# A change to a kernel

A Trainium2 kernel in Tile for eight cores. Each change is traced through the code before it is run; then its result is given, and at the end why.

## The reference

~~~python
import math
import jax, jax.numpy as jnp
from jax import lax
import numpy as np
D_MODEL = 1024
BATCH = 1
SEQ = 1024
DEPTH = 1
RWKV_HEAD = 64
D_RWKV = D_MODEL // 2
N_RWKV_HEADS = D_RWKV // RWKV_HEAD
DECAY_LORA = 64
AAA_LORA = 64
GATE_LORA = 160
LN_X_EPS = 64e-5
D_CONV = D_MODEL // 2
CONV_WIDTH = 3
N_MEM = 256
N_XHEADS = 4
XHEAD_DIM = D_MODEL // N_XHEADS
D_FF = 4 * D_MODEL
RMS_EPS = 1e-6
SPLITS = (D_RWKV, D_RWKV, D_RWKV, DECAY_LORA, AAA_LORA, GATE_LORA,
          D_CONV, D_CONV, D_CONV,
          D_MODEL, D_MODEL)
D_IN = sum(SPLITS)
RWKV_COLS = 3 * D_RWKV + DECAY_LORA + AAA_LORA + GATE_LORA
kernel_name = "hybrid_rwkv7_shortconv_xattn_block"
def rms_norm(x, g):
    xf = x.astype(jnp.float32)
    y = xf * lax.rsqrt(jnp.mean(xf * xf, axis=-1, keepdims=True) + RMS_EPS)
    return (y * g.astype(jnp.float32)).astype(x.dtype)
def token_shift(p):
    return jnp.pad(p[:, :-1], ((0, 0), (1, 0), (0, 0)))
def wkv7_scan(r, w, k, v, a, b):
    bsz, _, h, n = r.shape
    def step(state, inp):
        r_t, w_t, k_t, v_t, a_t, b_t = inp
        sa = jnp.einsum("bhvk,bhk->bhv", state, a_t)
        state = (state * w_t[:, :, None, :]
                 + sa[..., None] * b_t[:, :, None, :]
                 + v_t[..., None] * k_t[:, :, None, :])
        return state, jnp.einsum("bhvk,bhk->bhv", state, r_t)
    xs = tuple(jnp.moveaxis(t, 1, 0) for t in (r, w, k, v, a, b))
    s0 = jnp.zeros((bsz, h, n, n), jnp.float32)
    _, ys = lax.scan(step, s0, xs)
    return jnp.moveaxis(ys, 0, 1)
def rwkv7_branch(r, k, v, wd, ad, gd, w0, w_lora_w, a0, w_lora_a, w_lora_g,
                 k_k, k_a, r_k, ln_x_w, ln_x_b):
    bsz, s, _ = r.shape
    f32 = jnp.float32
    log_w = -jax.nn.softplus(-(w0 + jnp.tanh(wd) @ w_lora_w)) - 0.5
    decay = jnp.exp(-jnp.exp(log_w.astype(f32)))
    a = jax.nn.sigmoid(a0 + ad @ w_lora_a)
    g = jax.nn.sigmoid(gd) @ w_lora_g
    def heads(t):
        return t.reshape(bsz, s, N_RWKV_HEADS, RWKV_HEAD).astype(f32)
    kk = heads(k * k_k)
    kk = kk / jnp.maximum(jnp.sqrt(jnp.sum(kk * kk, axis=-1, keepdims=True)), 1e-12)
    k = k * (1.0 + (a - 1.0) * k_a)
    rh, kh, vh, ah, wh = heads(r), heads(k), heads(v), heads(a), heads(decay)
    y = wkv7_scan(rh, wh, kh, vh, -kk, kk * ah)
    mu = jnp.mean(y, axis=-1, keepdims=True)
    var = jnp.mean(jnp.square(y - mu), axis=-1, keepdims=True)
    y = (y - mu) * lax.rsqrt(var + LN_X_EPS)
    y = y.reshape(bsz, s, D_RWKV) * ln_x_w.astype(f32) + ln_x_b.astype(f32)
    bonus = jnp.sum(rh * kh * r_k.astype(f32), axis=-1, keepdims=True) * vh
    y = y + bonus.reshape(bsz, s, D_RWKV)
    return y.astype(r.dtype) * g
def short_conv_branch(bg, cg, xc, conv_w):
    u = cg * xc
    y = lax.conv_general_dilated(
        u, conv_w.astype(u.dtype), window_strides=(1,),
        padding=[(CONV_WIDTH - 1, 0)],
        dimension_numbers=("NWC", "WIO", "NWC"),
        feature_group_count=D_CONV)
    return bg * y
def memory_cross_attention(h, mem_n, w_q, w_kv, w_xo):
    bsz, s, _ = h.shape
    n_mem = mem_n.shape[1]
    q = (h @ w_q).reshape(bsz, s, N_XHEADS, XHEAD_DIM)
    k, v = jnp.split(mem_n @ w_kv, 2, axis=-1)
    k = k.reshape(bsz, n_mem, N_XHEADS, XHEAD_DIM)
    v = v.reshape(bsz, n_mem, N_XHEADS, XHEAD_DIM)
    scores = jnp.einsum("bshd,bmhd->bhsm", q, k).astype(jnp.float32) / math.sqrt(XHEAD_DIM)
    probs = jax.nn.softmax(scores, axis=-1).astype(v.dtype)
    o = jnp.einsum("bhsm,bmhd->bshd", probs, v).reshape(bsz, s, D_MODEL)
    return o @ w_xo
def setup_float32(seed: int = 0) -> dict:
    key = jax.random.key(0)
    ks = jax.random.split(key, 32)
    it = iter(range(32))
    f32 = jnp.float32
    L = DEPTH
    def nrm(shape, scale):
        return scale * jax.random.normal(ks[next(it)], shape, f32)
    def gain(shape):
        return 1.0 + 0.05 * jax.random.normal(ks[next(it)], shape, f32)
    return {
        "x": nrm((BATCH, SEQ, D_MODEL), 1.0),
        "mem": nrm((BATCH, N_MEM, D_MODEL), 1.0),
        "norm_mix": gain((L, D_MODEL)),
        "w_in": nrm((L, D_MODEL, D_IN), D_MODEL ** -0.5),
        "b_gate": nrm((L, 2 * D_MODEL), 0.01),
        "mu_shift": jax.random.uniform(ks[next(it)], (L, RWKV_COLS), f32),
        "w0": jax.random.uniform(ks[next(it)], (L, D_RWKV), f32, -6.0, -1.0),
        "w_lora_w": nrm((L, DECAY_LORA, D_RWKV), 0.1 * DECAY_LORA ** -0.5),
        "a0": nrm((L, D_RWKV), 0.1),
        "w_lora_a": nrm((L, AAA_LORA, D_RWKV), AAA_LORA ** -0.5),
        "w_lora_g": nrm((L, GATE_LORA, D_RWKV), GATE_LORA ** -0.5),
        "k_k": 0.85 + nrm((L, D_RWKV), 0.05),
        "k_a": gain((L, D_RWKV)),
        "r_k": nrm((L, N_RWKV_HEADS, RWKV_HEAD), 0.1),
        "ln_x_w": gain((L, D_RWKV)),
        "ln_x_b": nrm((L, D_RWKV), 0.01),
        "conv_w": nrm((L, CONV_WIDTH, 1, D_CONV), CONV_WIDTH ** -0.5),
        "w_proj_a": nrm((L, D_RWKV, D_MODEL), D_RWKV ** -0.5),
        "w_proj_b": nrm((L, D_CONV, D_MODEL), D_CONV ** -0.5),
        "w_out_mix": nrm((L, D_MODEL, D_MODEL), D_MODEL ** -0.5),
        "norm_xattn": gain((L, D_MODEL)),
        "norm_mem": gain((L, D_MODEL)),
        "w_q": nrm((L, D_MODEL, D_MODEL), D_MODEL ** -0.5),
        "w_kv": nrm((L, D_MODEL, 2 * D_MODEL), D_MODEL ** -0.5),
        "w_xo": nrm((L, D_MODEL, D_MODEL), D_MODEL ** -0.5),
        "norm_mlp": gain((L, D_MODEL)),
        "w_up": nrm((L, D_MODEL, D_FF), D_MODEL ** -0.5),
        "w_down": nrm((L, D_FF, D_MODEL), D_FF ** -0.5),
        "norm_final": gain((D_MODEL,)),
    }
def reference_float32(x, mem, norm_mix, w_in, b_gate, mu_shift, w0, w_lora_w, a0, w_lora_a,
              w_lora_g, k_k, k_a, r_k, ln_x_w, ln_x_b, conv_w, w_proj_a, w_proj_b,
              w_out_mix, norm_xattn, norm_mem, w_q, w_kv, w_xo, norm_mlp, w_up,
              w_down, norm_final):
    offsets = np.cumsum(SPLITS)[:-1].tolist()
    for i in range(DEPTH):
        h = rms_norm(x, norm_mix[i])
        p = h @ w_in[i]
        p_rw = p[..., :RWKV_COLS]
        p_rw = p_rw + (token_shift(p_rw) - p_rw) * mu_shift[i]
        p = jnp.concatenate([p_rw, p[..., RWKV_COLS:]], axis=-1)
        r, k, v, wd, ad, gd, cb, cc, cx, ga, gb = jnp.split(p, offsets, axis=-1)
        out_a = rwkv7_branch(r, k, v, wd, ad, gd, w0[i], w_lora_w[i], a0[i], w_lora_a[i],
                             w_lora_g[i], k_k[i], k_a[i], r_k[i], ln_x_w[i], ln_x_b[i])
        out_b = short_conv_branch(cb, cc, cx, conv_w[i])
        bg_a, bg_b = jnp.split(b_gate[i], 2)
        merged = (jax.nn.sigmoid(ga + bg_a) * (out_a @ w_proj_a[i])
                  + jax.nn.sigmoid(gb + bg_b) * (out_b @ w_proj_b[i]))
        x = x + merged @ w_out_mix[i]
        mem_n = rms_norm(mem, norm_mem[i])
        x = x + memory_cross_attention(rms_norm(x, norm_xattn[i]), mem_n,
                                       w_q[i], w_kv[i], w_xo[i])
        hm = rms_norm(x, norm_mlp[i])
        x = x + jnp.square(jax.nn.relu(hm @ w_up[i])) @ w_down[i]
    return rms_norm(x, norm_final)
_drawn_inputs = setup_float32
def setup_float32(seed=0):
    import zlib
    import numpy as np
    out = dict(_drawn_inputs(seed))
    spreads = {}
    factors = {'b_gate': 8.0,
     'w_lora_w': 8.0,
     'a0': 6.042,
     'k_k': 4.264,
     'k_a': 4.005,
     'ln_x_w': 4.198,
     'ln_x_b': 8.0,
     'norm_xattn': 8.0,
     'norm_mem': 7.587,
     'norm_mlp': 6.105}
    for name, (base, spread) in spreads.items():
        noise = np.random.default_rng([zlib.crc32(name.encode()), seed]).standard_normal(out[name].shape)
        drawn = base * np.exp(spread * noise) if base else spread * noise
        out[name] = __import__('jax').numpy.asarray(drawn.astype(out[name].dtype))
    for name, factor in factors.items():
        out[name] = (out[name] * factor).astype(out[name].dtype)
    return out
def setup_inputs():
    return {k: jnp.asarray(v).astype(jnp.bfloat16) for k, v in setup_float32(0).items()}
def reference(**inputs):
    out = reference_float32(**{k: v.astype(jnp.float32) for k, v in inputs.items()})
    return jax.tree.map(lambda v: v.astype(jnp.bfloat16), out)
~~~

## The kernel

This version passes the check below. Parts that the changes do not touch are left out, as marked.

~~~python
import math
import numpy as np
import ml_dtypes
import concourse.bass as bass
from concourse import mybir
from concourse.kernels.custom_comms.mesh import tile_mesh_allgather_device
BF = mybir.dt.bfloat16
F32 = mybir.dt.float32
F32R = mybir.dt.float32r
H = mybir.dt.float16
AF = mybir.ActivationFunctionType
OP = mybir.AluOpType
AX = mybir.AxisListType
GROUPS = [list(range(8))]
# ... lines 15 to 21 stand in the diff
    return {}
def _consts():
    s = np.arange(P)[:, None]
    t = np.arange(P)[None, :]
    blk = (s // 64 == t // 64).astype(np.float32)
    parts = [
        np.eye(P),
        blk,
        np.eye(P) - blk / 64.0,
        blk / 64.0,
# ... lines 32 to 39 stand in the diff
    V, S, G, T, SP = nc.vector, nc.scalar, nc.gpsimd, nc.tensor, nc.sync
    out = outs[0]
    cnp = _consts()
    ctab = nc.inline_tensor(cnp, name="ctab")
    ptab = nc.inline_tensor(np.array([[0, 0]] + [[1, 1]] * 7, np.float32).reshape(8, 2, 1), name="ptab")
    pid_sp = SP.partition_id()
    pid_v = V.partition_id()
    def dbg(name, ap):
        if DBG_ON:
            shp = list(ap.shape)
# ... lines 50 to 56 stand in the diff
            return ppb.tile(shape, dt, name="pf", tag="pf")
        DTS = {BF: 2, H: 2, F32: 4, F32R: 4}
        def sb(name, shape, dt=H, **kw):
            return kp.tile(shape, dt, name=name, **kw)
        def a1(name, dt=H, n=P):
            return kp.tile([P, 4, n], dt, name=name, tag="a1", bufs=24)
        def a2(name, shape=None, dt=F32):
            return kp.tile(shape or [P, 4, P], dt, name=name, tag="a2", bufs=A2)
        def f4(name, shape, dt):
            return kp.tile(shape, dt, name=name, tag="f4", bufs=4)
        def after(inst, prev):
            tc.add_manual_dep(inst.ins, prev.ins.name, mybir.DependencyInfo(mybir.DependencyClass.NoSync, mybir.DependencyReason.DATA), reason="issue order")
        xr = sb("xr", [P, 1024], BF)
        SP.dma_start(out=xr[:], in_=ins["x"][0, bass.ds(pid_sp * 128, 128), :])
        xh = sb("xh", [2, 1024], BF, tag="hn", bufs=2)
        SP.dma_start(out=xh[:], in_=ins["x"][0, bass.ds(((pid_sp + 7) & 7) * 128 + 126, 2), :])
        flag = sb("flag", [2, 1], F32)
        SP.dma_start(out=flag[:], in_=ptab[bass.ds(pid_sp, 1), :, :].rearrange("a p f -> (a p) f"))
        cst = sb("cst", [P, cnp.shape[1]])
        S.dma_start(out=cst[:, 0:128], in_=ctab[:, 0:128])
        warm = sb("warm", [1, 1], F32)
        V.memset(warm[:], 0.0)
        S.activation(warm[:], warm[:], AF.Exp)
        ident = cst[:, 0:128]
        blk1 = cst[:, 128:256]
        cent = cst[:, 256:384]
# ... lines 83 to 90 stand in the diff
                    src = ins[n][0].rearrange("(c h) n -> c (h n)", h=2)
                elif n == "conv_w":
                    src = ins[n][0].rearrange("k o (c p) -> (k o c) p", p=P)
                elif n == "mu":
                    src = ins["mu_shift"][0, 0:1792].rearrange("(c p) -> c p", p=P)
                elif n == "mu2":
# ... lines 97 to 103 stand in the diff
        prB = sb("prB", [64, P], BF)
        lw = sb("lw", [P, 512], BF)
        lg = sb("lg", [P, 2, 512], BF)
        win = ins["w_in"][0].rearrange("(k p) n -> p k n", p=P)
        hist = []
        def wdma(dst, src):
            d = SP.dma_start(out=dst, in_=src)
            if len(hist) >= NOUT:
                tc.add_manual_dep(d.ins, hist[-NOUT].ins.name, mybir.DependencyInfo(mybir.DependencyClass.Sync, mybir.DependencyReason.DATA), reason="dma queue depth")
            hist.append(d)
        def wload(src, shape):
            t = kp.tile(shape, BF, name="wb", tag="wb", bufs=NRING)
            hlf = shape[1] // 2
            wdma(t[:, 0:hlf, :], src[:, 0:hlf, :])
            wdma(t[:, hlf:, :], src[:, hlf:, :])
            return t
        w_lo = sb("wlo", [P, 8, 288], BF)
        wdma(w_lo[:], win[:, :, 1536:1824])
        SP.dma_start(out=lw[0:64, :], in_=ins["w_lora_w"][0])
# ... lines 123 to 132 stand in the diff
        memt = [mem2[:, 0, :], mem2[:, 1, :]]
        wkv = ins["w_kv"][0].rearrange("(k p) n -> p k n", p=P)
        w_kv = kp.tile([P, 8, 256], BF, name="wb", tag="wb", bufs=NRING)
        wdma(w_kv[:, :, 0:128], wkv[:, :, bass.ds(pid_sp * 128, 128)])
        wdma(w_kv[:, :, 128:256], wkv[:, :, bass.ds(pid_sp * 128 + 1024, 128)])
        w_kvk = w_kv[:, :, 0:128]
        w_kvv = w_kv[:, :, 128:256]
        w_cc = wload(win[:, :, 1824 + 512:1824 + 1024], [P, 8, 512])
        w_cx = wload(win[:, :, 1824 + 1024:1824 + 1536], [P, 8, 512])
# ... lines 142 to 144 left out
        w_pb = wload(ins["w_proj_b"][0].rearrange("(k p) n -> p k n", p=P), [P, 4, 1024])
        w_pa = wload(ins["w_proj_a"][0].rearrange("(k p) n -> p k n", p=P), [P, 4, 1024])
        def wload2(nm):
            v = ins[nm][0].rearrange("(k p) n -> p k n", p=P)
            return [wload(v[:, :, 512 * i:512 * (i + 1)], [P, 8, 512]) for i in range(2)]
        w_o = wload2("w_out_mix")
        w_q = wload2("w_q")
        w_x = wload2("w_xo")
# ... lines 153 to 159 stand in the diff
        V.tensor_copy(identr[:], ident)
        pps = ps([P, 39], BF)
        T.transpose(pps[:], prA[:], identb[0:39, 0:39])
        prm = sb("prm", [P, 39], F32)
        V.tensor_copy(prm[:], pps[:])
        hprm = sb("hprm", [P, 16], F32)
        V.tensor_scalar(out=hprm[:], in0=prm[:, 23:39], scalar1=0.5, scalar2=None, op0=OP.mult)
        omu = sb("omu", [P, 15], F32)
# ... lines 168 to 182 stand in the diff
        def bc(ap, n):
# ... lines 184 to 190 stand in the diff
            sbb = sb(name + "_sb", [rows, 1], F32)
            i1 = S.activation(ja[0:rows, :], x[:, 0:512], AF.Square, scale=1.0 / 32, accum_out=sa[:])
            i2 = V.scalar_tensor_tensor(out=jb[0:rows, :], in0=x[:, 512:1024], scalar=1.0 / 1024, in1=x[:, 512:1024], op0=OP.mult, op1=OP.mult, accum_out=sbb[:])
            if order:
# ... lines 195 to 205 stand in the diff
            rs = rms_rows(x, name, order=order)
            hn = kp.tile([P, 1024], H, name=name + "_hn", tag="hn", bufs=2)
            pa = pool([P, 4, P], H)
            pb = pool([P, 4, P], H)
            S.activation(hn[:, 0:384], x[:, 0:384], AF.Copy, scale=rs[:])
            V.tensor_scalar(out=hn[:, 384:1024], in0=x[:, 384:1024], scalar1=rs[:], scalar2=None, op0=OP.mult)
            for k in (4, 5, 6, 7, 3, 0, 1, 2):
                T.transpose((pa if k < 4 else pb)[:, k % 4, :], hn[:, k * 128:(k + 1) * 128], ident)
            V.tensor_tensor(out=dst[:, 4:8, doff:doff + P], in0=pb[:], in1=bc(gcol[:, 4:8], P), op=OP.mult)
            for k in range(2):
                S.activation(dst[:, k, doff:doff + P], pa[:, k, :], AF.Copy, scale=gcol[:, k:k + 1])
# ... lines 217 to 225 stand in the diff
        V.tensor_tensor(out=hT[:, :, 0:2], in0=phh[:], in1=bc(gmix, 2), op=OP.mult)
        def proj_tile(w, c0, mucol, dst):
            p = ps([P, 130])
            for k in range(8):
                T.matmul(p[:], w[:, k, c0:c0 + 128], hT[:, k, :], start=(k == 0), stop=(k == 7))
            q = sb("mq", [P, P], F32, tag="mq", bufs=3)
            S.activation(q[:], p[:, 1:129], AF.Copy, scale=mu[:, mucol:mucol + 1])
            V.scalar_tensor_tensor(out=dst, in0=p[:, 2:130], scalar=omu[:, mucol:mucol + 1], in1=q[:], op0=OP.mult, op1=OP.add)
# ... lines 234 to 238 left out
        for hp in range(4):
            T.matmul(pw[:, hp, :], lw[0:64, hp * 128:(hp + 1) * 128], wdad[0:64, :], start=True, stop=True)
        for hp in range(4):
            T.matmul(pa_[:, hp, :], lw[64:128, hp * 128:(hp + 1) * 128], wdad[64:128, :], start=True, stop=True)
        thw = a2("thw")
        tha = a1("tha")
        for hp in range(4):
            S.activation(thw[:, hp, :], pw[:, hp, :], AF.Tanh, scale=0.5, bias=hw0[:, hp:hp + 1])
        for hp in range(4):
            S.activation(tha[:, hp, :], pa_[:, hp, :], AF.Tanh, scale=0.5, bias=ha0[:, hp:hp + 1])
# ... lines 249 to 258 stand in the diff
                T.matmul(pn[:, 2 * hp:2 * hp + 2], sq[:, hp, :], red.rearrange("p (a b) -> p a b", b=64)[:, :, 0], start=True, stop=True)
            n8 = sb(name + "_n8", [P, 8], F32)
            V.tensor_scalar(out=n8[:], in0=pn[:], scalar1=cval, scalar2=None, op0=op)
            r8 = sb(name + "_r8", [P, 8], F32R)
            ri = G.tensor_tensor(out=r8[:], in0=n8[:], in1=mh[:], op=OP.pow)
            pe = ps([P, 4, P])
            for hh in range(8):
                par, hp = hh // 4, hh % 4
                T.matmul(pe[par * 64:par * 64 + 64, hp, :], r8[:, 2 * hp + par:2 * hp + par + 1].to_broadcast([P, 64]), identr[:], start=True, stop=True)
            return pe, ri
        pkn, kn_i = head_rsqrt(ksq, blk1, OP.max, 1e-24, "kn")
        c05 = 0.5 * math.exp(-0.5)
        lgw = a2("lgw")
        V.tensor_scalar(out=lgw[:], in0=thw[:], scalar1=-c05, scalar2=-c05, op0=OP.mult, op1=OP.add)
        gs = a2("gs")
        V.tensor_tensor_scan(out=gs[:].rearrange("p a b -> p (a b)"), data0=rst[:].rearrange("p a b -> p (a b)"), data1=lgw[:].rearrange("p a b -> p (a b)"), initial=0.0, op0=OP.mult, op1=OP.add)
# ... lines 275 to 277 left out
        V.tensor_tensor(out=gx[:, :, 1:129], in0=gs[:], in1=bc(gm[:], P), op=OP.subtract)
        V.tensor_scalar(out=gx[:, :, 0], in0=gm[:], scalar1=-1.0, scalar2=None, op0=OP.mult)
        e1 = sb("e1", [P, 4, 129], F32)
# ... lines 281 to 296 stand in the diff
                p = ps([P, 4, P])
                r0 = par * 64
                for hp in range(4):
                    T.matmul(p[:, hp, :], lh[r0:r0 + 64, hp, :], rh[r0:r0 + 64, hp, :], start=True, stop=True)
                V.tensor_tensor(out=o[:, par * 4:par * 4 + 4, :], in0=p[:], in1=mask.unsqueeze(1).to_broadcast([P, 4, P]), op=OP.mult)
            return o
        LT = amat(bb, ab, mstr, "LT")
        Xs = [[None, None], [None, None]]
        for g in range(2):
            x0t = a1("x0t")
            V.tensor_tensor(out=x0t[:], in0=LT[:, g * 4:g * 4 + 4, :], in1=mlev[0].unsqueeze(1).to_broadcast([P, 4, P]), op=OP.mult)
            V.tensor_tensor(out=x0t[:], in0=x0t[:], in1=ident.unsqueeze(1).to_broadcast([P, 4, P]), op=OP.add)
            p = ps([P, 4, P], H)
            for i in range(4):
                T.transpose(p[:, i, :], x0t[:, i, :], ident)
# ... lines 312 to 344 stand in the diff
        t32v = t32[:].rearrange("p a b -> p (a b)").rearrange("p (h n) -> p h n", h=8)
        for j in range(2):
            lo, hi = slice(j * 64, j * 64 + 32), slice(j * 64 + 32, j * 64 + 64)
            p = ps([P, 8, 32])
            for hh in range(8):
                T.matmul(p[hi, hh, :], LT[lo, hh, hi], X8[lo, hh, lo], start=True, stop=True)
# ... lines 351 to 376 left out
        kf = a1("kf")
        for hp in range(4):
            G.tensor_scalar(out=kf[:, hp, :], in0=tha[:, hp, :], scalar1=hka[:, hp:hp + 1], scalar2=ohka[:, hp:hp + 1], op0=OP.mult, op1=OP.add)
# ... lines 380 to 390 stand in the diff
        S.copy(vc[:], pv[:])
        def tmaj(src, name):
            p = ps([P, 4, P], H)
            for hp in range(4):
                T.transpose(p[:, hp, :], src[:, hp, :], ident)
            o = a1(name)
# ... lines 397 to 418 stand in the diff
        pav = ps([P, 8, 64])
        for hh in range(8):
            T.matmul(pav[:, hh, :], akT[:, hh, :], hcol(vt, hh), start=True, stop=True)
        rhs = a2("rhs", [P, 8, P], H)
        V.tensor_copy(rhs[:, :, 64:128], pav[:])
        for par in range(2):
            G.tensor_copy(rhs[:, par * 4:par * 4 + 4, 0:64], at[:, :, par * 64:par * 64 + 64])
        wu = a2("wu", [P, 8, P], H)
# ... lines 427 to 431 left out
        mn = a1("mn")
        pm = ps([P, 4, 64])
        pN = ps([P, 4, 64])
        for hh in range(8):
            par, hp = hh // 4, hh % 4
            o = slice(par * 64, par * 64 + 64)
            T.matmul(pm[o, hp, :], wu[:, hh, 0:64], hcol(bpt, hh), start=True, stop=True)
        for hh in range(8):
            par, hp = hh // 4, hh % 4
# ... lines 441 to 475 stand in the diff
        arkT = amat(kb, rb, minc, "arkT")
        r0t = a1("r0t")
        G.tensor_tensor(out=r0t[:], in0=rT[:], in1=e0[:, :, 1:129], op=OP.mult)
        pq = ps([P, 4, P])
        for hh in range(8):
# ... lines 481 to 487 stand in the diff
            o = slice(par * 64, par * 64 + 64)
            T.matmul(py[o, hp, :], wu[:, hh, 64:128], arbT[:, hh, :], start=True, stop=False)
# ... lines 490 to 495 stand in the diff
            proj_tile(w_lo, 128 + 32 * j, 13 + j, gd[:])
            tg = sb("tg%d" % j, [P, P], tag="gd", bufs=2)
            S.activation(tg[:], gd[:], AF.Tanh, scale=0.5)
            G.tensor_scalar(out=sg[:, j, :], in0=tg[:], scalar1=0.5, scalar2=0.5, op0=OP.mult, op1=OP.add)
        pg = ps([P, 4, P])
        for hp in range(4):
            for j in range(2):
                T.matmul(pg[:, hp, :], lg[:, j, hp * 128:(hp + 1) * 128], sg[:, j, :], start=(j == 0), stop=(j == 1))
# ... lines 504 to 506 left out
        G.tensor_tensor(out=rkk[:], in0=rT[:], in1=k2[:], op=OP.mult)
        G.tensor_tensor(out=rkk[:], in0=rkk[:], in1=bc(rk, P), op=OP.mult)
        pbn = ps([P, 4, P])
        T.matmul(pbn[:], blk1, rkk[:], start=True, stop=True)
        g2 = a2("g2")
        V.tensor_tensor(out=g2[:], in0=pbn[:], in1=vT[:], op=OP.mult)
        G.tensor_tensor(out=g2[:], in0=g2[:], in1=bc(lnb, P), op=OP.add)
# ... lines 514 to 519 stand in the diff
        yc = a2("yc")
        V.tensor_tensor(out=yc[:], in0=pyy[:], in1=y0[:], op=OP.add)
        ysq = a1("ysq", BF)
        S.activation(ysq[:], yc[:], AF.Square)
        pvr, _ = head_rsqrt(ysq, blkm, OP.add, 64e-5, "yn")
        yg = a2("yg")
        V.tensor_tensor(out=yg[:], in0=yc[:], in1=g1[:], op=OP.mult)
        V.tensor_tensor(out=yg[:], in0=pvr[:], in1=yg[:], op=OP.mult)
        oaT = a1("oaT")
        V.tensor_tensor(out=oaT[:], in0=yg[:], in1=g2[:], op=OP.add)
# ... lines 530 to 536 stand in the diff
        for k in range(8):
            T.matmul(p[:], w_kvk[:, k, :], mnT[:, k, :], start=(k == 0), stop=(k == 7))
        S.copy(kvsf[:, 0:256], p[:])
        p = pf([P, 2, P])
        for mt in range(2):
# ... lines 542 to 548 stand in the diff
                T.matmul(p[:, sl, :] if sl is not None else p[:], w[:, k, c0:c0 + 128], hT[:, k, off:off + n], start=(k == 0), stop=(k == 7))
        uT = sb("uT", [P, 4, 130])
        for ct in range(4):
            p = pf([P, 130])
            plain_tile(w_cc, ct * 128, 130, p, None, 0)
            ccs = sb("ccs", [P, 130], tag="mq2", bufs=2)
            S.copy(ccs[:], p[:])
            p = pf([P, 130])
# ... lines 557 to 566 left out
        G.tensor_tensor(out=cv[0][:], in0=cv[0][:], in1=cv[1][:], op=OP.add)
        G.tensor_tensor(out=cv[0][:], in0=cv[0][:], in1=cv[2][:], op=OP.add)
        obT = a1("obT")
        G.tensor_tensor(out=obT[:], in0=cv[0][:], in1=cbs[:], op=OP.mult)
# ... lines 571 to 579 left out
        for half in range(2):
# ... lines 581 to 587 left out
        for half in range(2):
# ... lines 589 to 597 left out
        def rowmm(lhs, w, xin, xout, scale):
            for half in range(2):
# ... lines 600 to 602 left out
                sl = slice(half * 512, half * 512 + 512)
# ... lines 604 to 609 left out
        for half in range(2):
# ... lines 611 to 644 left out
        for half in range(2):
# ... lines 646 to 652 left out
        x2 = f4("x2", [P, 1024], F32)
        rowmm(oT, w_x, x1, x2, 1.0)
        dbg("x2", x2[:])
        hmT = a2("hmT", [P, 8, P], H)
        norm_T(x2[:], "xm", gmlp, hmT)
        u = sb("u", [P, 32, P], BF, tag="m8")
        for q in range(8):
            p = ps([P, 4, P])
            for i in range(4):
                for k in range(8):
                    T.matmul(p[:, i, :], w_u[q][:, k, i * 128:(i + 1) * 128], hmT[:, k, :], start=(k == 0), stop=(k == 7))
# ... lines 664 to 683 stand in the diff
~~~

## The check

Each version is built for the chip and then run in the instruction-level simulator with its race detector on. The run must end, and the outputs must be finite and agree with the reference within bounds. A version can fail by a data race, a semaphore race, a deadlock, NaN or inf, wrong values, a read of memory that it has not written, or a refusal by the build. The simulator fills memory that was never written with NaN and refuses most reads of bytes that still belong to an earlier tile. Tile gives a tile its slot at its first write; tiles of one tag take their slots in the order in which the code first writes them, while other ready work may be reordered; a deadlock over slots is found when the kernel is built.

## Change 1, to the kernel above

~~~diff
--- before.py
+++ after.py
@@ -15,7 +15,7 @@
 P = 128
 DBG = None
 DBG_ON = False
-A2 = 17
+A2 = 18
 NRING = 9
 NOUT = 4
 def input_shard_spec():
@@ -32,8 +32,9 @@
         (t > s),
         (t >= s),
     ]
-    for b in (1, 2, 4, 8, 16, 32, 64):
-        parts.append(((t // b) % 2 == 1) & ((s // b) == (t // b) - 1))
+    parts.append((t % 2 == 1) & (s == t - 1))
+    for b in (2, 4, 8, 16):
+        parts.append(((s // b) % 2 == 1) & ((t // b) == (s // b) - 1))
     return np.concatenate([np.asarray(p, np.float32) for p in parts], axis=1).astype(np.float16)
 def kernel(tc, ins, outs):
     nc = tc.nc
@@ -50,7 +51,7 @@
             d = nc.dram_tensor("dbg_" + name, shp, ap.dtype)
             G.dma_start(out=d[tuple(slice(None) for _ in shp)], in_=ap)
             DBG[name] = "dbg_" + name
-    with tc.sbuf_pool(name="keep", bufs=1) as kp, tc.psum_pool(name="psa", bufs=5) as ppa, tc.psum_pool(name="psb", bufs=3) as ppb:
+    with tc.sbuf_pool(name="keep", bufs=1) as kp, tc.psum_pool(name="psa", bufs=6) as ppa, tc.psum_pool(name="psb", bufs=2) as ppb:
         def ps(shape, dt=F32):
             return ppa.tile(shape, dt, name="ps", tag="ps")
         def pf(shape, dt=F32):
@@ -83,8 +84,9 @@
         blkm = cst[:, 384:512]
         mstr = cst[:, 512:640]
         minc = cst[:, 640:768]
-        mlev = [cst[:, 768 + 128 * i:896 + 128 * i] for i in range(7)]
-        def prow_load(eng, prow, lst):
+        mlev = [cst[:, 768 + 128 * i:896 + 128 * i] for i in range(1)]
+        mlevT = [cst[:, 896 + 128 * i:1024 + 128 * i] for i in range(4)]
+        def prow_load(eng, prow, lst, order=None):
             r = 0
             for n, c in lst:
                 if n == "r_k":
@@ -97,7 +99,9 @@
                     src = ins["mu_shift"][0:1, 1696:1824]
                 else:
                     src = ins[n][0].rearrange("(c p) -> c p", p=P)
-                eng.dma_start(out=prow[r:r + c, :], in_=src)
+                d = eng.dma_start(out=prow[r:r + c, :], in_=src)
+                if order is not None:
+                    after(d, order)
                 r += c
         prA = sb("prA", [39, P], BF)
         prow_load(SP, prA, [("norm_mix", 8), ("mu", 14), ("mu2", 1), ("w0", 4), ("a0", 4), ("k_k", 4), ("k_a", 4)])
@@ -123,10 +127,6 @@
         SP.dma_start(out=lw[64:128, :], in_=ins["w_lora_a"][0])
         w_k = wload(win[:, :, 512:1024], [P, 8, 512])
         SP.dma_start(out=cst[:, 128:], in_=ctab[:, 128:])
-        G.memset(lg[0:96, 1, :], 0.0)
-        G.dma_start(out=lg[:, 0, :], in_=ins["w_lora_g"][0, 0:128, :])
-        G.dma_start(out=lg[96:128, 1, :], in_=ins["w_lora_g"][0, 128:160, :])
-        prow_load(G, prB, [("norm_mem", 8), ("conv_w", 12), ("b_gate", 16), ("r_k", 4), ("ln_x_w", 4), ("ln_x_b", 4), ("norm_xattn", 8), ("norm_mlp", 8)])
         w_r = wload(win[:, :, 0:512], [P, 8, 512])
         w_v = wload(win[:, :, 1024:1536], [P, 8, 512])
         mem2 = wload(ins["mem"][0].rearrange("(i p) n -> p i n", p=P), [P, 2, 1024])
@@ -153,7 +153,7 @@
         wup = ins["w_up"][0].rearrange("(k p) n -> p k n", p=P)
         w_u = [wload(wup[:, :, 512 * i:512 * (i + 1)], [P, 8, 512]) for i in range(8)]
         wdn = ins["w_down"][0].rearrange("(k p) n -> p k n", p=P)
-        w_d = [wload(wdn[:, 4 * i:4 * (i + 1), :], [P, 4, 1024]) for i in range(8)]
+        w_d = [[wload(wdn[:, 8 * i:8 * (i + 1), 512 * h:512 * h + 512], [P, 8, 512]) for i in range(4)] for h in range(2)]
         identb = sb("identb", [P, P], BF)
         V.tensor_copy(identb[:], ident)
         identr = sb("identr", [P, P], F32R)
@@ -168,15 +168,8 @@
         V.tensor_scalar(out=omu[:], in0=prm[:, 8:23], scalar1=-1.0, scalar2=1.0, op0=OP.mult, op1=OP.add)
         ohka = sb("ohka", [P, 4], F32)
         V.tensor_scalar(out=ohka[:], in0=prm[:, 35:39], scalar1=-0.5, scalar2=1.0, op0=OP.mult, op1=OP.add)
-        gmix, mu, kk_ = prm[:, 0:8], prm[:, 8:23], prm[:, 31:35]
+        gmix, mu, gkk = prm[:, 0:8], prm[:, 8:23], prm[:, 31:35]
         hw0, ha0, hka = hprm[:, 0:4], hprm[:, 4:8], hprm[:, 12:16]
-        ppsB = ps([P, 64], BF)
-        T.transpose(ppsB[:], prB[:], identb[0:64, 0:64])
-        prmB = sb("prmB", [P, 64], F32)
-        V.tensor_copy(prmB[:], ppsB[:])
-        hbg = sb("hbg", [P, 16], F32)
-        V.tensor_scalar(out=hbg[:], in0=prmB[:, 20:36], scalar1=0.5, scalar2=None, op0=OP.mult)
-        gmem, cw, rk, lnw, lnb, gxa, gmlp = prmB[:, 0:8], prmB[:, 8:20], prmB[:, 36:40], prmB[:, 40:44], prmB[:, 44:48], prmB[:, 48:56], prmB[:, 56:64]
         rst = sb("rst", [P, 4, P])
         V.memset(rst[:], 1.0)
         V.memset(rst[:, :, 0:1], 0.0)
@@ -184,7 +177,7 @@
             return ap.unsqueeze(2).to_broadcast([P, ap.shape[1], n])
         mh = sb("mh", [P, 8], F32)
         V.memset(mh[:], -0.5)
-        def rms_rows(x, name, rows=P, extra=None, order=None):
+        def rms_rows(x, name, rows=P, order=None):
             ja = kp.tile([P, 512], BF, name="ja", tag="ja", bufs=1)
             jb = kp.tile([P, 512], BF, name="jb", tag="jb", bufs=1)
             sa = sb(name + "_sa", [rows, 1], F32)
@@ -195,11 +188,9 @@
                 after(i1, order[0])
                 after(i2, order[1])
             ms = sb(name + "_ms", [rows, 1], F32)
-            G.tensor_scalar(out=ms[:], in0=sa[:], scalar1=sbb[:], scalar2=1e-6, op0=OP.add, op1=OP.add)
+            V.tensor_scalar(out=ms[:], in0=sa[:], scalar1=sbb[:], scalar2=1e-6, op0=OP.add, op1=OP.add)
             rs = sb(name + "_rs", [rows, 1], F32)
             G.tensor_tensor(out=rs[:], in0=ms[:], in1=mh[0:rows, 0:1], op=OP.pow)
-            if extra is not None:
-                G.tensor_tensor(out=rs[:], in0=rs[:], in1=extra, op=OP.mult)
             return rs
         def norm_T(x, name, gcol, dst, doff=0, pool=None, order=None):
             pool = pool or ps
@@ -217,9 +208,19 @@
             V.tensor_tensor(out=dst[:, 2:4, doff:doff + P], in0=pa[:, 2:4, :], in1=bc(gcol[:, 2:4], P), op=OP.mult)
         hT = sb("hT", [P, 8, 130])
         norm_T(xr[:], "x", gmix, hT, doff=2)
-        rsh = rms_rows(xh[:], "xh", rows=2, extra=flag[:])
+        jh = kp.tile([2, 1024], BF, name="jh", tag="hn", bufs=2)
+        msh = sb("msh", [2, 1], F32)
+        S.activation(jh[:], xh[:], AF.Square, scale=1.0 / 32, accum_out=msh[:])
+        G.tensor_scalar(out=msh[:], in0=msh[:], scalar1=1e-6, scalar2=None, op0=OP.add)
+        rsh = sb("rsh", [2, 1], F32)
+        G.tensor_tensor(out=rsh[:], in0=msh[:], in1=mh[0:2, 0:1], op=OP.pow)
+        G.tensor_tensor(out=rsh[:], in0=rsh[:], in1=flag[:], op=OP.mult)
         hnh = kp.tile([2, 1024], H, name="hnh", tag="hn", bufs=2)
-        V.tensor_scalar(out=hnh[:], in0=xh[:], scalar1=rsh[:], scalar2=None, op0=OP.mult)
+        g_i = G.tensor_scalar(out=hnh[:], in0=xh[:], scalar1=rsh[:], scalar2=None, op0=OP.mult)
+        after(G.memset(lg[0:96, 1, :], 0.0), g_i)
+        after(G.dma_start(out=lg[:, 0, :], in_=ins["w_lora_g"][0, 0:128, :]), g_i)
+        after(G.dma_start(out=lg[96:128, 1, :], in_=ins["w_lora_g"][0, 128:160, :]), g_i)
+        prow_load(G, prB, [("norm_mem", 8), ("conv_w", 12), ("b_gate", 16), ("r_k", 4), ("ln_x_w", 4), ("ln_x_b", 4), ("norm_xattn", 8), ("norm_mlp", 8)], order=g_i)
         phh = ps([P, 8, 2], H)
         for k in range(8):
             T.transpose(phh[:, k, :], hnh[:, k * 128:(k + 1) * 128], ident[0:2, 0:2])
@@ -249,10 +250,9 @@
         kT = a1("kT")
         for hp in range(4):
             proj_tile(w_k, hp * 128, 4 + hp, kT[:, hp, :])
-        kx = a1("kx")
-        V.tensor_tensor(out=kx[:], in0=kT[:], in1=bc(kk_, P), op=OP.mult)
         ksq = a1("ksq", BF)
-        V.tensor_tensor(out=ksq[:], in0=kx[:], in1=kx[:], op=OP.mult)
+        for hp in range(4):
+            S.activation(ksq[:, hp, :], kT[:, hp, :], AF.Square, scale=gkk[:, hp:hp + 1])
         def head_rsqrt(sq, red, op, cval, name):
             pn = ps([P, 8])
             for hp in range(4):
@@ -281,16 +281,22 @@
         S.activation(e1[:], gx[:], AF.Exp)
         ei = a2("ei")
         ei_i = S.activation(ei[:], gx[:, :, 1:129], AF.Exp, scale=-1.0)
+        kx = a1("kx")
+        V.tensor_tensor(out=kx[:], in0=kT[:], in1=bc(gkk, P), op=OP.mult)
+        kxe = a2("kxe")
+        V.tensor_tensor(out=kxe[:], in0=kx[:], in1=e1[:, :, 0:128], op=OP.mult)
         asg = a1("asg")
         V.tensor_scalar(out=asg[:], in0=tha[:], scalar1=0.5, scalar2=0.5, op0=OP.mult, op1=OP.add)
-        kk = a1("kk")
-        V.tensor_tensor(out=kk[:], in0=pkn[:], in1=kx[:], op=OP.mult)
-        bT = a1("bT")
-        V.tensor_tensor(out=bT[:], in0=kk[:], in1=asg[:], op=OP.mult)
+        kxa = a1("kxa")
+        V.tensor_tensor(out=kxa[:], in0=kx[:], in1=asg[:], op=OP.mult)
+        kxi = a2("kxi")
+        V.tensor_tensor(out=kxi[:], in0=kxa[:], in1=ei[:], op=OP.mult)
         ab = a2("ab", dt=F32R)
-        V.scalar_tensor_tensor(out=ab[:], in0=kk[:], scalar=-1.0, in1=e1[:, :, 0:128], op0=OP.mult, op1=OP.mult)
+        V.scalar_tensor_tensor(out=ab[:], in0=pkn[:], scalar=-1.0, in1=kxe[:], op0=OP.mult, op1=OP.mult)
         bb = a2("bb", dt=F32R)
-        bb_i = V.tensor_tensor(out=bb[:], in0=bT[:], in1=ei[:], op=OP.mult)
+        bb_i = V.tensor_tensor(out=bb[:], in0=pkn[:], in1=kxi[:], op=OP.mult)
+        rn = a2("rn")
+        S.copy(rn[:], pkn[:])
         def amat(lh, rh, mask, name):
             o = a2(name, [P, 8, P], H)
             for par in range(2):
@@ -312,33 +318,29 @@
             x0 = a1("x0")
             (V.tensor_copy if g == 0 else S.copy)(x0[:], p[:])
             Xs[g] = [x0, x0t]
-        mT = []
-        for lv in range(1, 5):
-            m = a2("mT%d" % lv, [P, 8, P], H)
-            (G if lv in (2, 4) else V).tensor_tensor(out=m[:], in0=LT[:], in1=mlev[lv].unsqueeze(1).to_broadcast([P, 8, P]), op=OP.mult)
-            mT.append(m)
         X8 = a2("X8", [P, 8, P], H)
         XT8 = a2("XT8", [P, 8, P], H)
         for lv in range(4):
+            msk = mlevT[lv].unsqueeze(1).to_broadcast([P, 4, P])
             for g in range(2):
-                cp = V.tensor_copy if g == 0 else S.copy
                 x, xt = Xs[g]
                 p = ps([P, 4, P])
                 for i in range(4):
-                    T.matmul(p[:, i, :], mT[lv][:, g * 4 + i, :], x[:, i, :], start=True, stop=False)
-                    T.matmul(p[:, i, :], ident, ident, start=False, stop=True)
+                    T.matmul(p[:, i, :], LT[:, g * 4 + i, :], x[:, i, :], start=True, stop=True)
                 t1 = a1("t1")
-                cp(t1[:], p[:])
+                V.tensor_tensor(out=t1[:], in0=p[:], in1=msk, op=OP.mult)
                 p1 = ps([P, 4, P])
                 for i in range(4):
-                    T.matmul(p1[:, i, :], xt[:, i, :], t1[:, i, :], start=True, stop=True)
+                    T.matmul(p1[:, i, :], ident, x[:, i, :], start=True, stop=False)
+                    T.matmul(p1[:, i, :], xt[:, i, :], t1[:, i, :], start=False, stop=True)
                 xn = a1("xn")[:] if lv < 3 else X8[:, g * 4:g * 4 + 4, :]
-                cp(xn, p1[:])
+                S.copy(xn, p1[:])
                 p2 = ps([P, 4, P])
                 for i in range(4):
-                    T.matmul(p2[:, i, :], t1[:, i, :], xt[:, i, :], start=True, stop=True)
+                    T.matmul(p2[:, i, :], ident, xt[:, i, :], start=True, stop=False)
+                    T.matmul(p2[:, i, :], t1[:, i, :], xt[:, i, :], start=False, stop=True)
                 xtn = a1("xtn")[:] if lv < 3 else XT8[:, g * 4:g * 4 + 4, :]
-                cp(xtn, p2[:])
+                (V.tensor_copy if g == 0 else S.copy)(xtn, p2[:])
                 Xs[g] = [xn, xtn]
         t32 = a1("t32", n=64)
         cps = (V.tensor_copy, S.copy)
@@ -380,11 +382,23 @@
         k2 = a1("k2")
         G.tensor_tensor(out=k2[:], in0=kT[:], in1=kf[:], op=OP.mult)
         kb = a2("kb", dt=F32R)
-        V.tensor_tensor(out=kb[:], in0=k2[:], in1=ei[:], op=OP.mult)
-        akT = amat(kb, ab, mstr, "akT")
-        vT = a1("vT")
-        for hp in range(4):
-            proj_tile(w_v, hp * 128, 8 + hp, vT[:, hp, :])
+        G.tensor_tensor(out=kb[:], in0=k2[:], in1=ei[:], op=OP.mult)
+        kk = a1("kk")
+        G.tensor_tensor(out=kk[:], in0=kx[:], in1=rn[:], op=OP.mult)
+        def proj4(w, mucol, name, pool):
+            raw = kp.tile([P, 4, 130], H, name=name + "r", tag="praw", bufs=2)
+            for hp in range(4):
+                p = pool([P, 130])
+                for k in range(8):
+                    T.matmul(p[:], w[:, k, hp * 128:hp * 128 + 128], hT[:, k, :], start=(k == 0), stop=(k == 7))
+                S.copy(raw[:, hp, :], p[:])
+            o = a1(name)
+            d = a1(name + "d")
+            G.tensor_tensor(out=d[:], in0=raw[:, :, 1:129], in1=raw[:, :, 2:130], op=OP.subtract)
+            G.tensor_tensor(out=d[:], in0=d[:], in1=bc(mu[:, mucol:mucol + 4], P), op=OP.mult)
+            G.tensor_tensor(out=o[:], in0=d[:], in1=raw[:, :, 2:130], op=OP.add)
+            return o
+        vT = proj4(w_v, 8, "vT", pf)
         vc = a1("vc")
         pv = ps([P, 4, P])
         T.matmul(pv[:], cent, vT[:], start=True, stop=True)
@@ -397,22 +411,28 @@
             S.copy(o[:], p[:])
             return o
         vt = tmaj(vc, "vt")
+        akT = amat(kb, ab, mstr, "akT")
         e0 = sb("e0", [P, 4, 129])
         after(G.memset(e0[:, :, 0:1], 1.0), kn_i)
         S.activation(e0[:, :, 1:129], gs[:], AF.Exp)
+        a0t = a1("a0t")
+        G.tensor_tensor(out=a0t[:], in0=kk[:], in1=e0[:, :, 0:128], op=OP.mult)
+        at = tmaj(a0t, "at")
         ef = a1("ef")
-        V.tensor_tensor(out=ef[:], in0=ei[:], in1=e1[:, :, 128:129].to_broadcast([P, 4, P]), op=OP.mult)
+        G.tensor_tensor(out=ef[:], in0=ei[:], in1=e1[:, :, 128:129].to_broadcast([P, 4, P]), op=OP.mult)
         epc = sb("epc", [P, 4], F32)
         S.activation(epc[:], gs[:, :, 127], AF.Exp)
-        a0t = a1("a0t")
-        V.scalar_tensor_tensor(out=a0t[:], in0=kk[:], scalar=-1.0, in1=e0[:, :, 0:128], op0=OP.mult, op1=OP.mult)
-        at = tmaj(a0t, "at")
         bp = a1("bp")
-        G.tensor_tensor(out=bp[:], in0=bT[:], in1=ef[:], op=OP.mult)
+        G.tensor_tensor(out=bp[:], in0=kk[:], in1=asg[:], op=OP.mult)
+        G.tensor_tensor(out=bp[:], in0=bp[:], in1=ef[:], op=OP.mult)
         bpt = tmaj(bp, "bpt")
         kp_ = a1("kp_")
         G.tensor_tensor(out=kp_[:], in0=k2[:], in1=ef[:], op=OP.mult)
         kpt = tmaj(kp_, "kpt")
+        dg = a1("dg", n=64)
+        i64 = sb("i64", [P, 64])
+        G.tensor_tensor(out=i64[:], in0=ident[:, 0:64], in1=ident[:, 64:128], op=OP.add)
+        G.tensor_tensor(out=dg[:], in0=i64[:].unsqueeze(1).to_broadcast([P, 4, 64]), in1=bc(epc[:], 64), op=OP.mult)
         def hcol(tl, hh):
             par, hp = hh // 4, hh % 4
             return tl[:, hp, par * 64:par * 64 + 64]
@@ -441,35 +461,11 @@
             o = slice(par * 64, par * 64 + 64)
             T.matmul(pN[o, hp, :], hcol(bpt, hh), wu[:, hh, 64:128], start=True, stop=False)
             T.matmul(pN[o, hp, :], hcol(kpt, hh), hcol(vt, hh), start=False, stop=True)
-        dg = a1("dg", n=64)
-        i64 = sb("i64", [P, 64])
-        G.tensor_tensor(out=i64[:], in0=ident[:, 0:64], in1=ident[:, 64:128], op=OP.add)
-        G.tensor_tensor(out=dg[:], in0=i64[:].unsqueeze(1).to_broadcast([P, 4, 64]), in1=bc(epc[:], 64), op=OP.mult)
-        V.tensor_tensor(out=mn[:, :, 0:64], in0=pm[:], in1=dg[:], op=OP.add)
-        S.copy(mn[:, :, 64:128], pN[:])
+        mn_v = V.tensor_tensor(out=mn[:, :, 0:64], in0=dg[:], in1=pm[:], op=OP.subtract)
+        mn_i = S.copy(mn[:, :, 64:128], pN[:])
         mnall = sb("mnall", [P, 8, 512], tag="m8")
         tile_mesh_allgather_device(tc, mnall[:], mn[:].rearrange("p a b -> p (a b)"), "R p f -> S p R f", replica_groups=GROUPS)
-        mbd = sb("mbd", [P, 7, 4, P])
-        after(G.memset(mbd[:], 0.0), kn_i)
-        tall = f4("tall", [P, 8, 4, 64], H)
-        after(G.memset(tall[:, 0, :, :], 0.0), kn_i)
-        tbd = a1("tbd")
-        after(G.memset(tbd[:], 0.0), kn_i)
-        mnv = mnall[:].rearrange("p c (a b) -> p c a b", a=4)
-        V.tensor_copy(mbd[0:64, :, :, 0:64], mnv[0:64, 0:7, :, 0:64])
-        S.copy(mbd[64:128, :, :, 64:128], mnv[64:128, 0:7, :, 0:64])
-        V.tensor_copy(tall[:, 1, :, :], mnv[:, 0, :, 64:128])
-        for c in range(1, 7):
-            p = ps([P, 4, 64])
-            for hp in range(4):
-                T.matmul(p[:, hp, :], mbd[:, c, hp, :], tall[:, c, hp, :], start=True, stop=True)
-            V.tensor_tensor(out=tall[:, c + 1, :, :], in0=p[:], in1=mnv[:, c, :, 64:128], op=OP.add)
-        for par in range(2):
-            o = slice(par * 64, par * 64 + 64)
-            V.tensor_copy(tbd[o, :, par * 64:par * 64 + 64], tall[o, bass.ds(pid_v, 1), :, :].rearrange("p a b c -> p (a b) c"))
-        rT = a1("rT")
-        for hp in range(4):
-            proj_tile(w_r, hp * 128, hp, rT[:, hp, :])
+        rT = proj4(w_r, 0, "rT", pf)
         rb = a2("rb", dt=F32R)
         G.tensor_tensor(out=rb[:], in0=rT[:], in1=e1[:, :, 1:129], op=OP.mult)
         arbT = amat(bb, rb, minc, "arbT")
@@ -481,7 +477,7 @@
             par, hp = hh // 4, hh % 4
             T.matmul(pq[par * 64:par * 64 + 64, hp, :], wu[:, hh, 0:64], arbT[:, hh, :], start=True, stop=True)
         qT = a1("qT")
-        V.tensor_tensor(out=qT[:], in0=pq[:], in1=r0t[:], op=OP.add)
+        V.tensor_tensor(out=qT[:], in0=r0t[:], in1=pq[:], op=OP.subtract)
         py = ps([P, 4, P])
         for hh in range(8):
             par, hp = hh // 4, hh % 4
@@ -490,6 +486,13 @@
             T.matmul(py[o, hp, :], hcol(vt, hh), arkT[:, hh, :], start=False, stop=True)
         y0 = a2("y0")
         S.copy(y0[:], py[:])
+        ppsB = ps([P, 64], BF)
+        T.transpose(ppsB[:], prB[:], identb[0:64, 0:64])
+        prmB = sb("prmB", [P, 64], F32)
+        after(V.tensor_copy(prmB[:], ppsB[:]), bb_i)
+        hbg = sb("hbg", [P, 16], F32)
+        V.tensor_scalar(out=hbg[:], in0=prmB[:, 20:36], scalar1=0.5, scalar2=None, op0=OP.mult)
+        gmem, cw, rk, lnw, lnb, gxa, gmlp = prmB[:, 0:8], prmB[:, 8:20], prmB[:, 36:40], prmB[:, 40:44], prmB[:, 44:48], prmB[:, 48:56], prmB[:, 56:64]
         sg = sb("sg", [P, 2, P])
         for j in range(2):
             gd = sb("gd%d" % j, [P, P], tag="gd", bufs=2)
@@ -514,6 +517,27 @@
         G.tensor_tensor(out=g2[:], in0=g2[:], in1=gT[:], op=OP.mult)
         g1 = a1("g1")
         G.tensor_tensor(out=g1[:], in0=gT[:], in1=bc(lnw, P), op=OP.mult)
+        tall = f4("tall", [P, 8, 4, 64], H)
+        after(G.memset(tall[:, 0, :, :], 0.0), kn_i)
+        tbd = a1("tbd")
+        after(G.memset(tbd[:], 0.0), kn_i)
+        mnv = mnall[:].rearrange("p c (a b) -> p c a b", a=4)
+        V.tensor_copy(tall[:, 1, :, :], mnv[:, 0, :, 64:128])
+        for c in range(1, 7):
+            for par in range(2):
+                o = slice(par * 64, par * 64 + 64)
+                p = ps([P, 4, 64])
+                for hp in range(4):
+                    if par == 1:
+                        T.matmul(p[o, hp, :], ident[o, o], mnv[o, c, hp, 64:128], start=True, stop=False)
+                    T.matmul(p[o, hp, :], mnv[o, c, hp, 0:64], tall[o, c, hp, :], start=(par == 0), stop=True)
+                if par == 0:
+                    V.tensor_tensor(out=tall[o, c + 1, :, :], in0=p[o, :, :], in1=mnv[o, c, :, 64:128], op=OP.add)
+                else:
+                    S.copy(tall[o, c + 1, :, :], p[o, :, :])
+        for par in range(2):
+            o = slice(par * 64, par * 64 + 64)
+            V.tensor_copy(tbd[o, :, par * 64:par * 64 + 64], tall[o, bass.ds(pid_v, 1), :, :].rearrange("p a b c -> p (a b) c"))
         pyy = ps([P, 4, P])
         for hp in range(4):
             T.matmul(pyy[:, hp, :], tbd[:, hp, :], qT[:, hp, :], start=True, stop=True)
@@ -530,7 +554,7 @@
         dbg("oaT", oaT[:])
         mnT = f4("mnT", [P, 8, 256], H)
         for i in range(2):
-            norm_T(memt[i], "m%d" % i, gmem, mnT, doff=i * 128, pool=pf, order=(ei_i, bb_i))
+            norm_T(memt[i], "m%d" % i, gmem, mnT, doff=i * 128, pool=pf, order=(mn_i, mn_v))
         kvs = a1("kvs")
         kvsf = kvs[:].rearrange("p a b -> p (a b)")
         p = pf([P, 256])
@@ -542,7 +566,7 @@
             for k in range(8):
                 T.matmul(p[:, mt, :], mnT[:, k, mt * 128:(mt + 1) * 128], w_kvv[:, k, :], start=(k == 0), stop=(k == 7))
         S.copy(kvs[:, 2:4, :], p[:])
-        kva = sb("kva", [P, 8, 512])
+        kva = sb("kva", [P, 8, 512], tag="kva")
         tile_mesh_allgather_device(tc, kva[:], kvsf, "R p f -> S p R f", replica_groups=GROUPS)
         def plain_tile(w, c0, n, p, sl, off):
             for k in range(8):
@@ -664,20 +688,43 @@
             ur = a1("ur")
             S.activation(ur[:], p[:], AF.Relu)
             V.tensor_tensor(out=u[:, q * 4:q * 4 + 4, :], in0=ur[:], in1=ur[:], op=OP.mult)
+        gfin = a2("gfin", [P, 1024], BF)
+        G.dma_start(out=gfin[:], in_=ins["norm_final"][:].partition_broadcast(P))
         x3 = f4("x3", [P, 1024], F32)
-        pd = [ps([P, 512]), ps([P, 512])]
-        for f in range(32):
-            for half in range(2):
-                T.matmul(pd[half][:], u[:, f, :], w_d[f // 4][:, f % 4, half * 512:half * 512 + 512], start=(f == 0), stop=(f == 31))
+        sf = sb("sf", [P, 2], F32)
+        pay0 = kp.tile([P, 512], BF, name="pay0", tag="ja", bufs=1)
+        pay1 = kp.tile([P, 514], BF, name="pay1")
+        outv = out[0].rearrange("(r p) f -> p r f", p=P)
+        rsf = sb("rsf", [P, 1], F32)
         for half in range(2):
             sl = slice(half * 512, half * 512 + 512)
-            V.tensor_tensor(out=x3[:, sl], in0=pd[half][:], in1=x2[:, sl], op=OP.add)
-        rs = rms_rows(x3[:], "xf")
-        gfin = a2("gfin", [P, 1024], BF)
-        G.dma_start(out=gfin[:], in_=ins["norm_final"][:].partition_broadcast(P))
-        of = a2("of", [P, 1024], BF)
-        V.scalar_tensor_tensor(out=of[:], in0=x3[:], scalar=rs[:], in1=gfin[:], op0=OP.mult, op1=OP.mult)
-        for half in range(2):
-            oall = kp.tile([P, 8, 512], BF, name="wb", tag="wb", bufs=NRING)
-            tile_mesh_allgather_device(tc, oall[:], of[:, half * 512:half * 512 + 512], "R p f -> S p R f", replica_groups=GROUPS)
-            SP.dma_start(out=out[0].rearrange("(r p) f -> p r f", p=P)[:, :, half * 512:half * 512 + 512], in_=oall[:])
+            p = ps([P, 512])
+            for f in range(32):
+                T.matmul(p[:], u[:, f, :], w_d[half][f // 8][:, f % 8, :], start=(f == 0), stop=(f == 31))
+            V.tensor_tensor(out=x3[:, sl], in0=p[:], in1=x2[:, sl], op=OP.add)
+            jz = a1("jz")
+            S.activation(jz[:].rearrange("p a b -> p (a b)"), x3[:, sl], AF.Square, scale=1.0 / 32, accum_out=sf[:, half:half + 1])
+            if half == 0:
+                V.tensor_tensor(out=pay0[:], in0=x3[:, sl], in1=gfin[:, sl], op=OP.mult)
+                oall0 = kp.tile([P, 8, 512], BF, name="wb", tag="wb", bufs=NRING)
+                tile_mesh_allgather_device(tc, oall0[:], pay0[:], "R p f -> S p R f", replica_groups=GROUPS)
+            else:
+                V.tensor_scalar(out=sf[:, 0:1], in0=sf[:, 0:1], scalar1=sf[:, 1:2], scalar2=1e-6, op0=OP.add, op1=OP.add)
+                G.tensor_tensor(out=rsf[:], in0=sf[:, 0:1], in1=mh[:, 0:1], op=OP.pow)
+                V.scalar_tensor_tensor(out=pay1[:, 0:512], in0=x3[:, sl], scalar=rsf[:], in1=gfin[:, sl], op0=OP.mult, op1=OP.mult)
+                V.tensor_copy(pay1[:, 512:513], rsf[:])
+                V.tensor_tensor(out=pay1[:, 513:514], in0=rsf[:], in1=pay1[:, 512:513], op=OP.subtract)
+                oall1 = kp.tile([P, 8, 514], BF, name="oall1", tag="kva")
+                tile_mesh_allgather_device(tc, oall1[:], pay1[:], "R p f -> S p R f", replica_groups=GROUPS)
+        SP.dma_start(out=outv[:, :, 512:1024], in_=oall1[:, :, 0:512])
+        rs8 = sb("rs8", [P, 8], F32)
+        V.tensor_tensor(out=rs8[:], in0=oall1[:, :, 512], in1=oall1[:, :, 513], op=OP.add)
+        on = kp.tile([P, 8, 512], BF, name="wb", tag="wb", bufs=NRING)
+        for q in range(2):
+            for r in range(4 * q, 4 * q + 4):
+                rsv = rs8[:, r:r + 1]
+                if r % 4 != 3:
+                    V.tensor_scalar(out=on[:, r, :], in0=oall0[:, r, :], scalar1=rsv, scalar2=None, op0=OP.mult)
+                else:
+                    S.activation(on[:, r, :], oall0[:, r, :], AF.Copy, scale=rsv)
+            SP.dma_start(out=outv[:, 4 * q:4 * q + 4, 0:512], in_=on[:, 4 * q:4 * q + 4, :])
~~~

### Trace

1. The hunks in order.
- `A2` 17 to 18. `_consts` holds one level mask plus four transposed ones.
- PSUM pools go from 5+3 to 6+2.
- `mlev` is cut to one, `mlevT` is added, and `prow_load` takes `order`.
- The Pool loads of `lg` and `prB` move behind `g_i`. `w_d` is re-tiled by column half.
- The `prmB` block moves later. `rms_rows` puts `ms` on Vector. The halo norm is inlined (`jh`, `msh`, tag `hn`).
- `ksq` goes to Scalar. `kxe`, `kxa`, `kxi` replace `kk`, `bT` in front of `ab`, `bb`.
- The doubling levels mask the product instead of `LT`.
- `kb`, `kk`, `ef`, `a0t` go to Pool. `proj4` is new (tag `praw`).
- The signs of `at`, `mn`, `qT` change.
- The state chain loses `mbd` and splits by `par`.
- `kva` gets a tag. The tail sends `pay0`, then `pay1` with the scale inside.

2. Constants. Six 128-wide parts come first, so `mlev[0]` is 768:896. `mlevT[3]` is `cst[:, 1280:1408]`, and the table has 6+1+4 = 11 parts = 1408 columns. It ends exactly. The printed later levels slice `LT[lo, hh, hi]` without a mask. Lines 351 to 376 are left out, so a use of `mlev[5]` there cannot be seen.

3. Do the levels compute the same inverse? `LT[s,t]` is stationary, so `T.matmul(p[:, i, :], LT[...], x[...])` gives L·x with row t on partitions. At level 0, b = 2 and x is block diagonal in 2-blocks, so (L·x)[t,c] uses only the sources in c's block. Masking L by block and masking L·x by block therefore agree. `mlevT` asks for an odd row block and column block = row block - 1, with the row on partitions: correct. Then `p1` = x + x·t1 and `p2` = xt + t1ᵀ·xt, its transpose. The old form put the identity in `t1`. At level 3, b = 16, the results go to `X8`, `XT8`, giving inverses of 32-blocks, which the `32` slices that follow expect.

4. Accumulation in those banks. For i = 0, `ident` has `start=True` and the `xt` matmul has `start=False`; i = 1 then starts again in the same bank. The Trainium skill's PSUM page says a start clears written-bits over the bank's quadrants but not data, and a group is lost only if it is still open. Group i closes before group i+1 opens, and TensorE matmuls complete in program order. No sum is lost.

5. PSUM slots. 6+2 = 8 banks. A level holds p, p1, p2. `norm_T(..., pool=pf)` holds `pa` and `pb`, exactly two, and both are read before the next `pf`. `proj4` holds one `pf` at a time, freed by `S.copy`. Lines 571 to 644 are left out; a need for three live `pf` tiles there cannot be tested.

6. Tag `hn`, two slots. First writes are `xh`, `x_hn`, `jh`, `hnh`. `xh` stays live until `hnh` is written, as `in0=xh[:]`. `x_hn` frees the other slot after its transposes, `jh` takes it and has no reader, and `hnh` takes it next. No cycle. `msh` is the sum of (x/32)², which is the mean over 1024; 1e-6, the power and `flag` follow, as before.

7. Moved loads. `lg` is first read at `pg`, `prB` at the `ppsB` transpose, both after the writes in code. The rows of `prB` sum to 8+12+16+4+4+4+8+8 = 64. Is any printed use of `rk`, `lnb`, `gmem`, `lnw` ahead of the new place? `bc(rk, P)`, `bc(lnb, P)`, `bc(lnw, P)` and `norm_T(memt...)` all come after. Each `after` edge points backwards on one engine: `bb_i` and `mn_v` on Vector, `mn_i` on Scalar, `g_i` and `kn_i` on Pool. No cycle arises.

8. `ab` = -pkn·kx·e1 and `bb` = pkn·kx·asg·ei, the same products as before. `ab`, `bb`, `mn`, `qT` and `t1` each have one PSUM input, which Vector may take. Pool's `kk` reads `rn`, an SBUF copy, so no Pool operand is in PSUM. `ksq` squares kT·gkk, the old kx².

9. Signs. `a0t` loses its -1, so `rhs[..., 0:64]` and, by linearity of the solve, `wu[..., 0:64]` flip. Its printed users are `pm` and `pq`; `mn` becomes dg - pm and `qT` becomes r0t - pq. `pN` and `py` use columns 64:128, which come from `akT` with `ab` still negative. Consistent. `dg` is now written before `mn` reads it.

10. `proj4`: d = (raw[1:129] - raw[2:130])·mu, plus raw[2:130], equals omu·p + mu·prev. `mucol` 8 and 0 match the old 8+hp and hp. `raw` is fully written over four `hp`.

11. State chain. At c = 1, par = 0, the stationary operand is `mnv[0:64,1,hp,0:64]`, the moving one `tall[0:64,1,hp,:]`, output `p[0:64]`, start and stop both true; Vector adds `mnv[...,64:128]`. For par = 1, `ident[64:128,64:128]` starts with N, then M·tall accumulates, and Scalar copies. c = 3 is alike; c = 6 writes `tall[:,7]`, the last index. Could the two row tiles collide in a bank? Each `par` calls `ps` anew, so two live tiles sit in different banks. Only `p[o]` is read, so no unwritten half is used. Index 0 is zeroed by Pool and index 1 copied from the gather before use. The block-diagonal product of `mbd` is the same arithmetic.

12. Slots in `a2` and `a1`. Items around the levels are `gs`, `ei`, `ab`, `bb`, `kxe`, `kxi`, `rn`, `LT`, `X8`, `XT8`: ten, with `thw` and `lgw` done. Later `kb`, `akT`, `rhs`, `wu` replace the dead ones. Eighteen leaves room. `a1` in a level holds about eleven of 24.

13. Weights. `wdn` has 32 k-blocks; `w_d[half][f // 8][:, f % 8, :]` covers f = 0 at block 0, f = 17 at tile 2 row 1, f = 31 at tile 3 row 7. After half 0 four `wb` tiles remain for half 1, so `oall0` finds one of nine slots, and `on` later.

14. The tail. `sf` columns sum to the mean; `rsf` is its power -0.5. `pay0` reuses `ja` (512 BF, same size) after the last norm. `pay1` columns 512 and 513 carry the scale as a bf16 high part and remainder, and `rs8` adds them per rank. Rows r = 3 and 7 go to Scalar, the other six to Vector, so all eight of `on` are written before the two stores. `oall1` takes the `kva` slot after attention's last read. The helper's body is not printed; whether a width of 514 suits it cannot be seen, and 1028 bytes per partition breaks no printed rule. `pay0` is rounded to bf16 once more than before, a relative error near 2⁻⁸ at most. `jz` in fp16 holds (x/32)², far below 65504 for x3 of some hundreds.

15. Space. `mbd` frees 7·4·128·2 = 7168 bytes; `a2` adds 2048, `praw` 2·1040, `pay1` 1028, the rest little. The sum shrinks.

16. No fault was found. The riskiest new access is the accumulated par = 1 chain in `tall`, closed by the fresh `p = ps([P, 4, 64])` per `par` and `start=(par == 0)`. What remains open is the unseen `mlev` use, the unseen `pf` use and the gather width. The forecast is that the version passes.

Verdict before the run: it passes the check (chance of passing: 83 in 100).

### Result

The version passed the check.

## Why change 1 passed

A near version produced NaN or inf:

~~~text
concourse.bass_interp.WorkerFailure: Worker process crashed during simulation: 3 (exit code 1), 4 (exit code 1)
Worker 3 raised bass_rust.NonfiniteError: pay1_2250 has 1 nan elements, 0.0015199416342412452%
(The other workers' errors are in this exception's `raised`, and on stderr.)
~~~

From that version to this one:

~~~diff
--- before.py
+++ after.py
@@ -713,12 +713,15 @@
                 G.tensor_tensor(out=rsf[:], in0=sf[:, 0:1], in1=mh[:, 0:1], op=OP.pow)
                 V.scalar_tensor_tensor(out=pay1[:, 0:512], in0=x3[:, sl], scalar=rsf[:], in1=gfin[:, sl], op0=OP.mult, op1=OP.mult)
-                V.tensor_copy(pay1[:, 512:514].bitcast(F32), rsf[:])
+                V.tensor_copy(pay1[:, 512:513], rsf[:])
+                V.tensor_tensor(out=pay1[:, 513:514], in0=rsf[:], in1=pay1[:, 512:513], op=OP.subtract)
                 oall1 = kp.tile([P, 8, 514], BF, name="oall1", tag="kva")
                 tile_mesh_allgather_device(tc, oall1[:], pay1[:], "R p f -> S p R f", replica_groups=GROUPS)
         SP.dma_start(out=outv[:, :, 512:1024], in_=oall1[:, :, 0:512])
+        rs8 = sb("rs8", [P, 8], F32)
+        V.tensor_tensor(out=rs8[:], in0=oall1[:, :, 512], in1=oall1[:, :, 513], op=OP.add)
         on = kp.tile([P, 8, 512], BF, name="wb", tag="wb", bufs=NRING)
         for q in range(2):
             for r in range(4 * q, 4 * q + 4):
-                rsv = oall1[:, r, 512:514].bitcast(F32)
+                rsv = rs8[:, r:r + 1]
                 if r % 4 != 3:
                     V.tensor_scalar(out=on[:, r, :], in0=oall0[:, r, :], scalar1=rsv, scalar2=None, op0=OP.mult)
~~~

The place most easily broken is the scale that travels inside the second output gather. `pay1` is a BF tile of 514 columns, and columns 512 and 513 must carry each rank's row scale `rsf`, an F32 value.

The near version stored it with `V.tensor_copy(pay1[:, 512:514].bitcast(F32), rsf[:])`. Four bytes of one float then lie in two BF elements. The upper half reads as an ordinary number, but the lower half is arbitrary mantissa bits; when its exponent field is all ones with a nonzero fraction, it reads as a NaN. The message counts exactly that: one NaN in `pay1`, 0.00152 percent of 128·514 = 65792 elements, on worker 3. The float itself was likely finite.

The passing version writes two real BF numbers: `V.tensor_copy(pay1[:, 512:513], rsf[:])`, then the remainder `in0=rsf[:], in1=pay1[:, 512:513], op=OP.subtract`. Both are finite whenever `rsf` is, and `rs8` adds them after the gather, keeping about sixteen significant bits.

The message shows that the simulator's finite check judged the elements of `pay1` as BF, the dtype in which the gather reads it. For the other risk, the split state chain, a fresh `p = ps([P, 4, 64])` per `par` keeps the two row tiles in different banks.

On a chip. No chip run of this version is shown, and a pass in the simulator leaves that open.

The trace in hindsight. The forecast was right. Step 14 decided the tail: it read columns 512 and 513 as "a bf16 high part and remainder" added by `rs8`, which is the true mechanism, though it did not say that raw float bits there would trip the finite check.

Step 15 is right that "The sum shrinks." `mbd` frees 7168 bytes, `a2` adds 2048, `praw` 2080 and `pay1` 1028, leaving 2012; `kxa`, `rn` and the rest take existing slots while `rs8`, `sf`, `msh` and `rsf` are small, and the mask table shrinks by two parts, 13 to 11; so that sum does hold.
One detail of step 14 is false: "all eight of `on` are written before the two stores." The loop over `q` issues the first store after rows 0 to 3 and the second after rows 4 to 7. Each store still follows the four rows that it reads, so the conclusion is not affected.

Steps 2, 5 and 14 left doubts on unprinted lines (`mlev` use, live `pf` tiles, gather width 514); the pass settles them for the simulator.

To carry over. When a change packs a float's raw bits into a narrower floating tile for transport, check whether each half, read in the tile's own dtype, can be NaN; a rounded part plus its remainder avoids this.
